# A change to a kernel

A Trainium2 kernel in Tile for eight cores. Each change is traced through the code before it is run; then its result is given, and at the end why.

## The inputs

From the reference program:

~~~python
D_MODEL = 1024
BATCH = 1
SEQ = 1024
DEPTH = 1
HEAD_DIM = 64
ROT_DIM = HEAD_DIM // 4
ROPE_THETA = 500000.0
NSA_HEADS = 8
NSA_KV_GROUPS = 2
NSA_HPG = NSA_HEADS // NSA_KV_GROUPS
CMP_BLOCK = 32
CMP_STRIDE = 16
CMP_HIDDEN = 256
SLC_BLOCK = 64
SLC_TOPK = 16
WINDOW = 512
NSA_QBLOCK = 64
FORCED_SCORE = 1e4
HGRN_HEADS = 4
HGRN_DK = 64
HGRN_DV = 64
HGRN_CHUNK = 64
MEM_HEADS = 4
MEM_TOKENS = 256
NSA_WIDTH = NSA_HEADS * HEAD_DIM
NSA_KV_WIDTH = NSA_KV_GROUPS * HEAD_DIM
HGRN_WIDTH = HGRN_HEADS * HGRN_DK
MEM_WIDTH = MEM_HEADS * HEAD_DIM
MIX_WIDTH = NSA_WIDTH + HGRN_WIDTH + MEM_WIDTH
IN_SIZES = (NSA_WIDTH, NSA_KV_WIDTH, NSA_KV_WIDTH, NSA_KV_WIDTH, NSA_KV_WIDTH, NSA_KV_WIDTH, NSA_KV_WIDTH,
            3 * NSA_HEADS, HGRN_WIDTH, HGRN_WIDTH, HGRN_WIDTH, HGRN_WIDTH, MEM_WIDTH)
IN_WIDTH = sum(IN_SIZES)
D_FF = 2816
EPS = 1e-6
MASK_VALUE = -1e30
kernel_name = "hybrid_nsa_hgrn2_memory_macaron"
~~~

## The kernel

This version passes the check below. Parts that the changes do not touch are left out, as marked.

~~~python
from contextlib import ExitStack
import numpy as np
import ml_dtypes
import concourse.bass as bass
from concourse import mybir
F32 = mybir.dt.float32
F16 = mybir.dt.float16
BF16 = mybir.dt.bfloat16
U16 = mybir.dt.uint16
ACT = mybir.ActivationFunctionType
ALU = mybir.AluOpType
AX = mybir.AxisListType
D = 1024
FF = 2816
EPS = 1e-6
ASC = 1.0 / 64.0
BIG = 60000.0
NEG = -1e30
GROUPS = [list(range(8))]
C_K, C_V, PW1 = 0, 256, 516
# ... lines 21 to 40 stand in the diff
    return {"ffn1_w_gate": (None, None, c), "ffn1_w_up": (None, None, c), "ffn1_w_down": (None, c, None)}
def _u16(a):
    a = np.ascontiguousarray(a)
    return a.view(np.uint16).reshape(a.shape[0], -1)
def _consts():
    i = np.arange(128)
    own = np.where(i[None, :] <= i[:, None], 0.0, NEG)
    far = np.where(i[None, :] > i[:, None], 0.0, NEG)
    masks = np.concatenate([np.eye(128), own, far, own.T, far.T], axis=1)
    masks = masks.astype(ml_dtypes.bfloat16)
    id16 = np.eye(128, dtype=np.float16)
    pos = np.arange(1024, dtype=np.float32)
    inv = (np.float32(500000.0) ** (-(np.arange(0, 16, 2, dtype=np.float32) / np.float32(16)))).astype(np.float32)
    ang = pos[:, None] * inv[None, :]
    c, sn = np.cos(ang), np.sin(ang)
    rope = np.concatenate([c, c, -sn, sn], axis=1).astype(np.float32)
    bm = np.zeros((8, 12 * 128), np.float16)
    for p in range(8):
        for r in range(8):
            if r >= p:
                bm[p, r * 128:(r + 1) * 128] = -BIG
# ... lines 62 to 73 left out
            sv[p, :, r] = float(r < p)
            sv[p, :, 8 + r] = 1.0 - float(r < p)
    hm = np.zeros((4, 128, 128), np.uint16)
    s, t = np.meshgrid(i, i, indexing="ij")
    for li, L in enumerate([64, 32, 16]):
        hm[li] = (s // (2 * L) == t // (2 * L)) & ((s // L) % 2 == 0) & ((t // L) % 2 == 1)
    hm[3] = (s // 16 == t // 16) & (s <= t)
    d16 = np.broadcast_to(np.eye(4, dtype=np.float32).reshape(1, 16), (128, 16))
    hm = np.ascontiguousarray(hm.transpose(1, 0, 2)).reshape(128, 512)
    fix = np.concatenate([_u16(id16), _u16(masks), hm, _u16(d16)], axis=1)
    own_t = np.concatenate([_u16(rope), _u16(cm), _u16(cmT.reshape(1024, 128)), _u16(sv.reshape(1024, 18))], axis=1)
    return dict(fix=fix, own=own_t, bm=bm)
def kernel(tc, ins, outs):
    nc = tc.nc
    es = ExitStack()
    with es:
        _body(tc, nc, ins, outs, es)
def _body(tc, nc, ins, outs, es):
    pid = nc.partition_id()
    C = {k: nc.inline_tensor(v, name="c_" + k) for k, v in _consts().items()}
    cp = es.enter_context(tc.sbuf_pool(name="const", bufs=1))
# ... lines 95 to 106 stand in the diff
            T.matmul(ps[:], zwm[:, 0:128], zwm[:], start=True, stop=True)
    es1 = ExitStack()
    ep = es1.enter_context(tc.sbuf_pool(name="early", bufs=1))
    fix = cp.tile([128, 1312], U16, name="fix")
    id16 = fix[:, 0:128].bitcast(F16)
    masks = fix[:, 128:768].bitcast(BF16)
    idb, m_own, m_far, m_ownT, m_farT = [masks[:, j * 128:(j + 1) * 128] for j in range(5)]
    hmk = fix[:, 768:1280].rearrange("p (a b) -> p a b", a=4)
    d16 = fix[:, 1280:1312].bitcast(F32).rearrange("p (h i) -> p h i", h=4)
    vecs = cp.tile([44, 128], BF16, name="vecs")
    hgain = cp.tile([128, 4, 64], BF16, name="hgains")
    xa = ep.tile([128, 8, D], BF16, name="xa", tag="xa")
    ownt = cp.tile([128, 64 + 192 + 36], U16, name="ownt")
    rope = ownt[:, 0:64].bitcast(F32)
    cmk = ownt[:, 64:128].bitcast(BF16)
    cmkT = ownt[0:64, 128:256].bitcast(BF16)
    svt = ownt[:, 256:292].bitcast(F32)
    xo = op.tile([128, D], BF16, name="xo")
    ksa = op.tile([128, 2, 8, 128], F16, name="ksa", tag="ksa")
    kwa = op.tile([128, 2, 5, 128], F16, name="kwa")
    def load_x(i, n):
# ... lines 128 to 162 left out
    def rstd_of(dst, ss, n):
        S.activation(dst, ss, ACT.Ln, bias=epsb[:dst.shape[0], 0:1], scale=1.0 / n)
        S.activation(dst, dst, ACT.Exp, scale=-0.5)
    def sumsq(dst, src, n):
        junk = a2.tile([128, D], F16, name="junk", bufs=1)
        S.activation(junk[:, :n], src, ACT.Square, accum_out=dst)
    def sumsq_v(dst, src, n):
        junk = a2.tile([128, D], BF16, name="junkv", tag="sq", bufs=1)
        V.tensor_tensor_reduce(out=junk[:, :n], in0=src, in1=src, scale=1.0, scalar=0.0, op0=ALU.mult, op1=ALU.add, accum_out=dst)
    hTa = ep.tile([128, 8, 8, 128], F16, name="hTa", tag="hTa")
# ... lines 173 to 181 left out
    def x_T(hf):
        sl = slice(4 * hf, 4 * hf + 4)
        for k in range(8):
            pt = bank([128, 4, 128])
# ... lines 186 to 192 left out
    aT1 = ep.tile([128, 3, 8, 128], F16, name="aT1")
    def up_mm(hf, fi):
        sl = slice(4 * hf, 4 * hf + 4)
        f0, fw = FT[fi]
        pg, pu = bank([128, 4, 128]), bank([128, 4, 128])
        for ps, tw in ((pg, wg), (pu, wu)):
            for k in range(8):
                T.matmul(ps[:fw], tw[:, k, f0:f0 + fw], hTa[:, k, sl, :], start=k == 0, stop=k == 7)
        return hf, fi, pg, pu
    def up_act(hf, fi, pg, pu):
        sl = slice(4 * hf, 4 * hf + 4)
        f0, fw = FT[fi]
        sg = a2.tile([128, 4, 128], F32, name="sg")
        S.activation(sg[:fw], pg[:fw], ACT.Silu)
        V.scalar_tensor_tensor(aT1[:fw, fi, sl, :], sg[:fw], ASC, pu[:fw], ALU.mult, ALU.mult)
    warm(20)
    x_stat(0)
    pv = bank([128, 8], BF16)
    T.transpose(pv[:], vecs[:8, :], idb[:8, :8])
    V.tensor_copy(gains[:, 0:8], pv[:])
# ... lines 213 to 219 stand in the diff
    S.preload_act_table_set("natural_log_exp_and_others")
    pv2 = bank([128, 36])
    T.matmul(pv2[:], vecs[:44, :], idb[:44, 8:44], start=True, stop=True)
    V.tensor_copy(gains[:, 8:44], pv2[:])
    for j in (0, 2):
        V.tensor_scalar(hgain[:, j, :], hgain[:, j, :], 0.125, None, ALU.mult)
    nc.scalar.dma_start(out=xo[:], in_=ins["x"][0][bass.ds(pid * 128, 128), :])
    nc.scalar.dma_start(out=ownt[:], in_=C["own"][bass.ds(pid * 128, 128), :])
    def chunk():
        return wp.tile([128, 8, 512], BF16, name="wchunk", tag="wchunk")
    def win_tile(c0, w):
        t = chunk()
        nc.sync.dma_start(out=t[:, :, :w], in_=ins["w_in"][0][:, c0:c0 + w].rearrange("(k p) f -> p k f", p=128))
        return t
    memc = chunk()[:].rearrange("p a b -> p (a b)")
    memx = memc[:, 0:2 * D].rearrange("p (k d) -> p k d", k=2)
    memh = memc[:, 2 * D:4 * D].bitcast(F16).rearrange("p (k t) -> p k t", k=8)
    nc.sync.dma_start(out=memx, in_=ins["mem"][0].rearrange("(k p) d -> p k d", p=128))
    w_mkv = chunk()
    w_mk, w_mv = w_mkv[:, :, 0:256], w_mkv[:, :, 256:512]
# ... lines 240 to 255 left out
    for t in (ksa, kwa):
        G.memset(t[64:128].rearrange("p a b c -> p (a b c)"), 0.0)
        G.memset(t[64:68].rearrange("p a b c -> p (a b c)"), 1.0)
# ... lines 259 to 262 left out
    qA = op.tile([128, 8, 128], F16, name="qA")
    qS = op.tile([128, 8, 128], F16, name="qS", tag="qS")
    qW = op.tile([128, 8, 128], F16, name="qW")
    for t in (qA, qS, qW):
        G.memset(t[64:128].rearrange("p a b -> p (a b)"), 0.0)
        G.memset(t[96:97].rearrange("p a b -> p (a b)"), BIG)
    vm = op.tile([128, 2, 4, 65], F16, name="vm")
    G.memset(vm[:, :, :, 64:65], 1.0)
    def scaled_T(src, r, mul, gcol, dst, ks, evac=("V", "A")):
        dg = a2.tile([128, 128], F16, name="dg")
        V.tensor_scalar(dg[:], id16, r, mul, ALU.mult, ALU.mult)
        plain_T(src, dg[:], gcol, dst, ks, evac)
    def plain_T(src, dg, gcol, dst, ks, evac=("V", "A")):
        ks = list(ks)
        for i in range(0, len(ks), 4):
            kk = ks[i:i + 4]
            n = len(kk)
            pt = bank([128, 4, 128])
# ... lines 281 to 287 left out
    def proj(wt, w, hT):
        ps = bank([128, 512])
# ... lines 290 to 292 left out
    def rope_to(dst, src, nh):
        t = a2.tile([128, 2, 8, 16], F32, name="ropet")
        bc = lambda a: a.unsqueeze(1).to_broadcast([128, nh, a.shape[1]])
# ... lines 296 to 299 left out
    def head_sq(srcs):
        sq = a2.tile([128, 8, 64], F32, name="sq", bufs=1)
        n = 0
        for s_ in srcs:
            m = s_.shape[1]
# ... lines 305 to 307 left out
    def head_fin(sq):
        n = sq.shape[1]
        ss = a2.tile([128, 8], F32, name="hss", bufs=4)
# ... lines 311 to 318 left out
        S.activation(dst, src, ACT.Relu, bias=c80[:, 0:1])
        S.activation(dst, dst, ACT.Exp, bias=c80[:, 0:1], scale=-1.0)
        S.activation(dst, dst, ACT.Ln, bias=one1[:, 0:1])
        S.activation(dst, dst, ACT.Exp, scale=-1.0)
# ... lines 323 to 349 left out
    def down(c0, w):
        pt = piece(part, c0, w)
        m = 512 // w
        for t in range(0, 8, m):
            po = bank([128, m, w])
# ... lines 355 to 359 left out
        with tc.collective(replica_groups=GROUPS, shared_outs=[rc], sems=1) as cc:
            (recv,) = cc.sems
            inc = cc.remote_dma_broadcast_einops(rc, pt, remote_sem=recv, rearrange="R p S f -> S p R f")
            cc.wait_inc(recv, inc, acquire=[rc])
    def x1_piece(i, c0, w):
        acc = bank([128, 512])
        rc = piece(rcv, c0, w)
        for r in range(8):
            T.matmul(acc[:, :w], id16, rc[:, r, :], start=r == 0, stop=r == 7)
        cs = slice(c0, c0 + w)
        V.scalar_tensor_tensor(x1[:, cs], acc[:, :w], 0.5 / ASC, xo[:, cs], ALU.mult, ALU.add)
        sumsq(ss1[:, i:i + 1], x1[:, cs], w)
        V.tensor_scalar(x1s[:, cs], x1[:, cs], ASC, None, ALU.mult)
    kmT = op.tile([64, 4, 256], F16, name="kmT")
    ssm = op.tile([128, 2], F32, name="ssm")
    for t in range(2):
        sumsq(ssm[:, t:t + 1], memx[:, t, :], D)
    rstd_of(ssm[:], ssm[:], D)
    down(*PIECES[0])
    for t in range(2):
        scaled_T(memx[:, t, :], ssm[:, t:t + 1], 1.0, 24, memh[:, :, t * 128:(t + 1) * 128], range(8))
# ... lines 381 to 387 stand in the diff
        return pk
    def mem_post(t, pk):
        sq = head_sq([pk[:, 0]])
        S.copy(vm[:, t, :, 0:64], pk[:, 1])
        kmf = a2.tile([128, 4, 64], F32, name="kmf")
        V.tensor_tensor(kmf[:], pk[:, 0], hg(3, 4), ALU.mult)
        rm = head_fin(sq)
        kmn = a2.tile([128, 4, 64], F16, name="kmn")
        V.tensor_tensor(kmn[:], kmf[:], bch(rm, 4), ALU.mult)
        return kmn
    def mem_T(t, kmn):
        ptm = bank([64, 4, 128], F16)
        for h in range(4):
            T.transpose(ptm[:, h, :], kmn[:, h, :], id16)
        S.copy(kmT[:, :, t * 128:(t + 1) * 128], ptm[:])
    lbt = op.tile([128, 4], F32, name="lbt")
    V.tensor_tensor(lbt[:, 0:2], gains[:, 40:42], gains[:, 42:44], ALU.subtract)
    sigmoid(lbt[:, 0:2], lbt[:, 0:2])
    V.tensor_scalar(lbt[:, 2:4], lbt[:, 0:2], -1.0, 1.0, ALU.mult, ALU.add)
    ppos = bank([128, 2, 16])
    for ai, a in enumerate("kv"):
# ... lines 409 to 412 left out
    kmn0 = mem_post(0, pk0)
    x1_piece(0, *PIECES[0])
    pk1 = mem_mm(1)
    x1_piece(1, *PIECES[1])
    x1_piece(2, *PIECES[2])
    es1.close()
    es2 = ExitStack()
    ap = es2.enter_context(tc.sbuf_pool(name="act", bufs=1, reuse_waits="tile"))
    def sum_rstd(ss, n, d):
        r = a2.tile([128, 1], F32, name="r1")
        V.tensor_reduce(r[:], ss[:, 0:n], AX.X, ALU.add)
        rstd_of(r[:], r[:], d)
        return r
    hT = ap.tile([128, 8, 128], F16, name="hT", tag="hT")
    r1 = sum_rstd(ss1, 3, D)
    mem_T(0, kmn0)
    warm(6)
    scaled_T(x1s, r1[:, 0:1], 1.0 / ASC, 8, hT, range(8))
    LAT, LATP = 0.14, 0.2
    ENG = {"V": V, "S": S, "G": G}
# ... lines 433 to 445 stand in the diff
        steps.append(dict(durs=durs, fn=fn, r=r.split(), w=w.split(), al=al, lat=lat, cols=int(durs["T"] * 1900) if cols is None and "T" in durs else cols))
# ... lines 447 to 462 stand in the diff
            st["fn"](ENG.get(e))
        assert len(seen) == len(steps)
    def cpy(e, dst, src):
        if e is S:
            S.copy(dst, src)
        else:
            e.tensor_copy(dst, src)
    def vw(key, h=None, parts=slice(0, 128), n=512, dt=F32):
        t = tl[key][parts]
        if len(t.shape) == 3:
            t = t.rearrange("p a b -> p (a b)")
        if dt != F32:
            t = t.bitcast(dt)
        t = t[:, :n]
        return t if h is None else t.rearrange("p (h d) -> p h d", h=h)
    def small(name, w):
        return ap.tile([128, w], F32, name=name)
    def step_proj(key, wt, w, dur):
        def f(e):
            for k in range(8):
                T.matmul(tl[key][:, :w], hT[:, k, :], wt[:, k, :w], start=k == 0, stop=k == 7)
# ... lines 484 to 491 left out
    G.memset(vpay[:, :, 64:65], 1.0)
    G.memset(ev1r[:, 0:4, :], 0)
# ... lines 494 to 503 left out
    op_("S", .2, lambda e: S.activation(vw("sqk", 8)[:, 0:2, :], kv3()[:, 4:6, :], ACT.Square), r="kv", w="sqk", al="sqk:s2")
    op_("V", .2, lambda e: V.tensor_tensor(kn[:, :, 0, :], kv3()[:, 4:6, :], hg(1, 2), ALU.mult), r="kv", w="kn0")
    step_proj("kw", w_kw, 280, 1.2)
    op_("S", .2, lambda e: S.activation(vw("sqk", 8)[:, 2:4, :], kw3()[:, 0:2, :], ACT.Square), r="kw sqk", w="sqk1")
    op_("V", .2, lambda e: V.tensor_tensor(kn[:, :, 1, :], kw3()[:, 0:2, :], hg(1, 2), ALU.mult), r="kw", w="kn1")
    op_("V", .34, lambda e: V.tensor_reduce(rk[:], vw("sqk", 8)[:, 0:4, :], AX.X, ALU.add), r="sqk sqk1", w="rk")
# ... lines 510 to 512 left out
    op_("V", .34, lambda e: V.tensor_tensor(kr[:], kn[:], rk[:].rearrange("p (b g) -> p g b", b=2).unsqueeze(3).to_broadcast([128, 2, 2, 64]), ALU.mult), r="kn rk kn0 kn1", w="kr")
# ... lines 514 to 517 left out
    op_("V", .2, lambda e: V.tensor_copy(kpay, vw("ptk", 2, n=256, dt=F16)), r="ptk", w="kpay")
# ... lines 519 to 525 left out
    op_("G", .2, f_ag1, r="kpay vp0 vp1", w="ev1", lat=3.7)
    op_("V", .14, lambda e: V.tensor_copy(ksa[0:64, :, 0, :], kpay[0:64]), r="kpay", w="ksao")
    op_("V", .14, lambda e: V.tensor_copy(kwa[0:64, :, 0, :], kpay[64:128]), r="kpay", w="kwao")
# ... lines 529 to 533 left out
    op_("S", .48, lambda e: S.activation(vw("sqq"), vw("qa"), ACT.Square), r="qa", w="sqq", al="sqq:s2")
    op_("V", .6, lambda e: V.tensor_tensor(qn_(), qa3(), hg(0, 8), ALU.mult), r="qa", w="qn", al="qn:s2")
    op_("V", .6, lambda e: V.tensor_reduce(rq[:], vw("sqq", 8), AX.X, ALU.add), r="sqq", w="rq")
    step_rstd(rq[:], "rq", 64)
    op_("V", .75, lambda e: rope_to(qn_(), qn_(), 8), r="qn", w="qn")
    op_("V", .6, lambda e: V.tensor_tensor(qr[:], qn_(), bch(rq[:], 8), ALU.mult), r="qn rq", w="qr")
# ... lines 540 to 543 left out
    for g in range(2):
        hs = slice(4 * g, 4 * g + 4)
        op_("SV", (.48, .34), lambda e, hs=hs: cpy(e, qA[0:64, hs, :], vw("ptq", 8, slice(0, 64), 1024, F16)[:, hs, :]), r="ptq", w="qA%d" % g)
    for g in range(2):
        hs = slice(4 * g, 4 * g + 4)
        op_("GV", (.55, .2), lambda e, hs=hs: cpy(e, qS[0:64, hs], qA[0:64, hs]), r="qA%d" % g, w="qS%d" % g)
        op_("GV", (.55, .2), lambda e, hs=hs: cpy(e, qW[0:64, hs], qA[0:64, hs]), r="qA%d" % g, w="qW%d" % g)
# ... lines 551 to 562 left out
    def f_hp(e):
        for ht in range(2):
            for ai in range(2):
                for k in range(16):
                    T.matmul(tl["hp"][:, 2 * ht + ai:2 * ht + ai + 1], w1["kv"[ai]][:, k, ht * 128:(ht + 1) * 128], posT[:, ai, k:k + 1], start=k == 0, stop=k == 15)
    op_("T", 1.6, f_hp, w="hp", al="hp", cols=64)
    hps = small("hps", 4)
    op_("SV", (.07, .07), lambda e: cpy(e, hps[:], tl["hp"][:, 0:4]), r="hp", w="hps")
# ... lines 571 to 577 left out
    op_("T", .9, lambda e: f_psT(e, 0), r="kca0 kca1", w="psT", al="psT", cols=512)
    op_("T", .9, lambda e: f_psT(e, 1), r="kca0 kca1", w="psT", cols=512)
    p2v = pay2[:, C_T:C_T + 128].rearrange("p (h b c) -> p h b c", h=2, b=2)
    psv = lambda: vw("psT", n=128).rearrange("p (h b c) -> p h b c", h=2, b=2)
    op_("V", .2, lambda e: V.tensor_tensor(p2v[:, :, 0, :].rearrange("p h (a c) -> p h a c", a=2), psv()[:, :, 0, :].rearrange("p h (a c) -> p h a c", a=2),
                                           hps[:].rearrange("p (h a) -> p h a", h=2).unsqueeze(3).to_broadcast([128, 2, 2, 16]), ALU.add), r="psT hps", w="p2t")
    op_("SV", (.13, .15), lambda e: cpy(e, p2v[:, :, 1, :], psv()[:, :, 1, :]), r="psT", w="p2u")
    fg = ap.tile([128, 2, 128], F32, name="fg")
    lf = ap.tile([128, 2, 128], F32, name="lf")
    kh = ap.tile([128, 2, 128], F32, name="kh")
    qh = ap.tile([128, 2, 128], F32, name="qh")
    E = ap.tile([128, 7, 256], F32, name="E", tag="E")
    Z = ap.tile([128, 7, 256], BF16, name="Z", tag="Z")
    vh = ap.tile([128, 4, 64], F16, name="vh")
    gh = ap.tile([128, 256], F32, name="gh")
    keT = ap.tile([128, 2, 128], BF16, name="keT")
    q2 = qh[:].rearrange("p a t -> p (a t)")
    k2 = kh[:].rearrange("p a t -> p (a t)")
    b = E[:, 5, :]
    def f_qf(e):
        for j in range(4):
            for k in range(8):
                T.matmul(vw("qf", 4)[:, j, :], w_qf[:, k, j * 128:(j + 1) * 128], hT[:, k, :], start=k == 0, stop=k == 7)
    op_("T", 2.15, f_qf, w="qf", al="qf")
    op_("S", .57, lambda e: S.activation(vw("sgf"), vw("qf"), ACT.Relu, bias=c80[:, 0:1]), r="qf", w="sgf", al="sgf:s2")
    op_("S", .52, lambda e: S.activation(vw("sgf"), vw("sgf"), ACT.Exp, bias=c80[:, 0:1], scale=-1.0), r="sgf", w="sgf")
    op_("S", .61, lambda e: S.activation(vw("sgf"), vw("sgf"), ACT.Ln, bias=one1[:, 0:1]), r="sgf", w="sgf")
    op_("S", .52, lambda e: S.activation(vw("sgf"), vw("sgf"), ACT.Exp, scale=-1.0), r="sgf", w="sgf")
# ... lines 606 to 612 stand in the diff
        for p in range(2):
            V.tensor_tensor_scan(E[:, 5, p * 128:(p + 1) * 128], ones[:], lf[:, p, :], 0.0, ALU.mult, ALU.add)
    op_("V", .64, f_scan, r="lf", w="E5")
    bvw = lambda L: b.rearrange("p (n l) -> p n l", l=L)
    op_("V", .34, lambda e: V.tensor_tensor(E[:, 6, :].rearrange("p (n l) -> p n l", l=128), bvw(128)[:, :, 127:128].to_broadcast([128, 2, 128]), bvw(128), ALU.subtract), r="E5", w="E6")
    Ex = lambda: vw("Ex", 2)
    op_("S", .52, lambda e: S.activation(Ex(), E[:, 5:7, :], ACT.Exp), r="E5 E6", w="Ex", al="Ex:s2")
    op_("VG", (.34, .68), lambda e: e.tensor_tensor(Z[:, 6, :], Ex()[:, 1, :], k2, ALU.mult), r="Ex kh", w="Z6")
    def f_pke(e):
        for p in range(2):
            T.transpose(vw("pke", 2, n=256, dt=BF16)[:, p, :], Z[:, 6, p * 128:(p + 1) * 128], idb)
    op_("T", .14, f_pke, r="Z6", w="pke", al="pke")
    op_("SV", (.26, .2), lambda e: cpy(e, keT[:], vw("pke", 2, n=256, dt=BF16)), r="pke", w="keT")
    step_proj("ig", w_ig, 512, 2.15)
    op_("SV", (.26, .34), lambda e: cpy(e, vh[:], vw("ig", n=256).rearrange("p (h d) -> p h d", d=64)), r="ig", w="vh")
    op_("SV", (.26, .34), lambda e: cpy(e, gh[:], vw("ig")[:, 256:512]), r="ig", w="gh")
    def f_pst(e):
        pst = vw("pst", 2, n=128)
        for hd in range(4):
            p, hh = hd // 2, hd % 2
            T.matmul(pst[hh * 64:hh * 64 + 64, p, :], keT[:, p, hh * 64:hh * 64 + 64], vh[:, hd, :], start=True, stop=True)
# ... lines 634 to 644 left out
    op_("G", .2, f_ag2, r="p2t p2u p2e p2s ev1", w="ev2", lat=3.6)
# ... lines 646 to 659 left out
    def load2(n, pool, tag):
        while n and len(tiles2) < len(pieces2):
# ... lines 662 to 680 left out
    step_sig(lambda: vw("sgg", n=256), lambda: gh[:], "sgg:s2", .4, "gh", "sgg")
    op_("GV", (.68, .34), lambda e: e.tensor_tensor(gh[:], gh[:], vw("sgg", n=256), ALU.mult), r="gh sgg", w="gh")
# ... lines 683 to 695 left out
    tl["pk1"] = pk1
    pkf = lambda c: pk1[:, c]
    op_("S", .26, lambda e: S.activation(vw("sqkm", 8)[:, 0:4, :], pkf(0), ACT.Square), r="pk1", w="sqkm", al="sqkm:s2")
    op_("SV", (.26, .34), lambda e: cpy(e, vm[:, 1, :, 0:64], pkf(1)), r="pk1", w="vm1")
    op_("V", .34, lambda e: V.tensor_tensor(kmf[:], pkf(0), hg(3, 4), ALU.mult), r="pk1", w="kmf")
    op_("V", .34, lambda e: V.tensor_reduce(rkm[:], vw("sqkm", 8)[:, 0:4, :], AX.X, ALU.add), r="sqkm", w="rkm")
# ... lines 702 to 711 left out
    op_("S", .26, lambda e: S.activation(vw("sqm", n=256), vw("qm", n=256), ACT.Square), r="qm", w="sqm", al="sqm:s2")
    op_("V", .34, lambda e: V.tensor_tensor(qmf[:], vw("qm", 4, n=256), hg(2, 4), ALU.mult), r="qm", w="qmf")
    op_("V", .34, lambda e: V.tensor_reduce(rqm[:], vw("sqm", 4, n=256), AX.X, ALU.add), r="sqm", w="rqm")
# ... lines 715 to 718 left out
    for hp in range(2):
# ... lines 720 to 724 left out
        op_("V", .6, lambda e, k=k, hp=hp: V.tensor_reduce(nmm[:, hp * 2:hp * 2 + 2], vw(k, 2), AX.X, ALU.max, negate=True), r=k, w="nmm%d" % hp)
        for j in range(2):
            op_("S", .36, lambda e, k=k, h=hp * 2 + j, j=j: S.activation(pm()[:, h, :], vw(k, 2)[:, j, :], ACT.Exp, bias=nmm[:, h:h + 1]), r=k + " nmm%d" % hp + (" pm" if hp + j else ""), w="pm" if hp + j == 0 else "pm%d" % (2 * hp + j), al="" if hp + j else "pm:s2")
# ... lines 728 to 731 left out
    op_("SV", (.9, .62), lambda e: cpy(e, pmT(), vw("ptp", 8, n=1024, dt=F16)), r="ptp", w="pmT", al="pmT:s2")
# ... lines 733 to 747 left out
    op_("V", .17, lambda e: V.tensor_scalar(dgm[:], id16, ssy[:, 1:2], None, ALU.mult), r="ssym", w="dgm")
# ... lines 749 to 754 left out
        op_("V", .17 * n, lambda e: V.tensor_tensor(mT[:, k0:k0 + n, :], vw(key, 4)[:, :n, :], gains[:, 32 + k0:32 + k0 + n].unsqueeze(2).to_broadcast([128, n, 128]), ALU.mult), r=key, w=w)
# ... lines 756 to 765 left out
    for g in range(2):
# ... lines 767 to 770 left out
        op_("G", .7, f_gw, r="ev1", w="kwa%d" % g)
        if g == 0:
            op_("G", .57, lambda e: cpy(e, vwin[:].rearrange("p r g d -> p r (g d)"), wsl[:, :, C_V + 130:C_V + 260]), r="ev1", w="vwin")
# ... lines 774 to 777 left out
    def step_masked(key, mask, g, kt, j0, dst, r, w):
        def f(e):
            ps = vw(key, 4)
            T.matmul(ps, idb, bc4(mask), start=True, stop=True)
            for j in range(4):
                T.matmul(ps[:, j, :], qA[:, g * 4 + j, :], kt[:, g, j0, :], start=False, stop=True, skip_group_check=True)
        op_("T", .55, f, r=r, w=key, al=key)
        op_("V", .6, lambda e: V.tensor_reduce(dst, vw(key, 4), AX.X, ALU.max), r=key, w=w)
# ... lines 786 to 794 left out
        key = "pn%d%d" % (g, br)
# ... lines 796 to 800 left out
    for g in range(2):
        step_masked("mo%d" % g, m_own, g, ksa, 0, mxs[:, g * 4:g * 4 + 4, 0], "qA%d ksao" % g, "mx%d0o" % g)
        for j in range(4):
            for c in range(2):
                h, n, key = g * 4 + j, (512, 384)[c], "ms%d%d%d" % (g, j, c)
                op_("T", (.27, .2)[c], lambda e, g=g, h=h, c=c, n=n, key=key: T.matmul(tl[key][:, :n], qA[:, h, :], ksa[:, g, 1 + 4 * c:1 + 4 * c + n // 128, :], start=True, stop=True),
                    r="qA%d ksa%d" % (g, g), w=key, al=key)
                op_("V", (.6, .47)[c], lambda e, h=h, c=c, n=n, key=key: V.tensor_reduce(mxs[:, h, 1 + c:2 + c], tl[key][:, :n], AX.X, ALU.max), r=key, w="mx%d0%d%d" % (g, j, c))
        step_fin(g, 0)
        step_masked("mf%d" % g, m_far, g, kwa, 4, mxw[:, g * 4:g * 4 + 4, 0], "qA%d kwa%d" % (g, g), "mx%d1o" % g)
        for j in range(4):
            h, key = g * 4 + j, "mw%d%d" % (g, j)
            def f_w(e, g=g, h=h, key=key):
                ps = vw(key, 4)
                T.matmul(ps, qA[:, h, :], kwa[:, g, 0:4, :], start=True, stop=True)
                T.matmul(ps[:, 0, :], idb, m_own, start=False, stop=True, skip_group_check=True)
            op_("T", .34, f_w, r="qA%d kwa%d kwao" % (g, g), w=key, al=key)
            op_("V", .6, lambda e, h=h, key=key: V.tensor_reduce(mxw[:, h, 1:2], tl[key][:], AX.X, ALU.max), r=key, w="mx%d1%d" % (g, j))
        step_fin(g, 1)
    oo = [[ap.tile([128, 4, 64], F32, name="oo%d%d" % (g, k)) for k in range(3)] for g in range(2)]
    for g in range(2):
        for br in range(2):
# ... lines 823 to 825 left out
            for j in range(nt):
                u = "%d%d%d" % (g, br, j)
                mask = m_ownT if j == 0 else (m_farT if (br == 1 and j == 4) else None)
                def f_sc(e, g=g, j=j, u=u, mask=mask, kt=kt, qt=qt):
                    ps = vw("sc" + u, 4)
                    if mask is not None:
                        T.matmul(ps, idb, bc4(mask), start=True, stop=False)
                    T.matmul(ps, kt[:, g, j, :], qt[:, g * 4:g * 4 + 4, :], start=mask is None, stop=True)
                op_("T", .27 if mask is None else .54, f_sc, r=qk + " " + kk, w="sc%s unit" % u, al="sc%s P%s:P" % (u, u))
                op_("S", .48, lambda e, u=u: S.activation(tl["P" + u][:], vw("sc" + u, 4), ACT.Exp), r="sc" + u, w="P" + u)
                def f_pv(e, g=g, br=br, j=j, u=u, po=po, nt=nt):
                    o = vw(po, 4, n=260)
                    for h in range(4):
                        T.matmul(o[:, h, :], tl["P" + u][:, h, :], (vsl, vwn)[br](g, j), start=j == 0 and h == 0, stop=j == nt - 1, skip_group_check=True)
                op_("T", .14, f_pv, r="P" + u + " ev1", w=po, al=po if j == 0 else "")
            def f_fin(e, g=g, br=br, po=po):
                ls = a2.tile([128, 4], F32, name="ls", bufs=4)
# ... lines 843 to 850 left out
    op_("V", .34, lambda e: V.scalar_tensor_tensor(qh[:], vw("sgf", 4)[:, 0:2, :], 0.125, vw("qf", 4)[:, 0:2, :], ALU.mult, ALU.mult), r="sgf qf", w="qh")
    for li, L in enumerate([64, 32, 16]):
        op_("GV", (.57, .34), lambda e, li=li, L=L: e.tensor_tensor(E[:, li, :].rearrange("p (n l) -> p n l", l=2 * L), bvw(2 * L),
                                                          bvw(2 * L)[:, :, L - 1:L].to_broadcast([128, 128 // L, 2 * L]), ALU.subtract), r="E5", w="E%d" % li)
    op_("GV", (.57, .34), lambda e: e.tensor_tensor(E[:, 3, :].rearrange("p (n l) -> p n l", l=16), bvw(16), bvw(16)[:, :, 7:8].to_broadcast([128, 16, 16]), ALU.subtract), r="E5", w="E3")
    op_("VG", (.2, .45), lambda e: e.tensor_scalar(E[:, 4, :], E[:, 3, :], -1.0, None, ALU.mult), r="E3", w="E4")
    op_("S", .72, lambda e: S.activation(E[:, 0:3, :], E[:, 0:3, :], ACT.Abs), r="E0 E1 E2", w="EA")
    op_("S", .72, lambda e: S.activation(E[:, 0:3, :], E[:, 0:3, :], ACT.Exp, scale=-1.0), r="EA", w="EA")
    op_("S", .5, lambda e: S.activation(E[:, 3:5, :], E[:, 3:5, :], ACT.Exp), r="E3 E4", w="EB")
    for li, L in enumerate([64, 32, 16]):
        for half, src, sk in ((0, k2, "kh"), (1, q2, "qh")):
            hv = lambda a, half=half, L=L: a.rearrange("p (n h l) -> p n h l", h=2, l=L)[:, :, half, :]
            op_("GV", (.41, .2), lambda e, li=li, src=src, hv=hv: e.tensor_tensor(hv(Z[:, li, :]), hv(E[:, li, :]), hv(src), ALU.mult), r="EA " + sk, w="Z%d%d" % (li, half))
    op_("GV", (.68, .34), lambda e: e.tensor_tensor(Z[:, 3, :], E[:, 3, :], q2, ALU.mult), r="EB qh", w="Z3")
    op_("GV", (.68, .34), lambda e: e.tensor_tensor(Z[:, 4, :], E[:, 4, :], k2, ALU.mult), r="EB kh", w="Z4")
    op_("GV", (.68, .34), lambda e: e.tensor_tensor(Z[:, 5, :], Ex()[:, 0, :], q2, ALU.mult), r="Ex qh", w="Z5")
    for hh in range(2):
        r_ = slice(hh * 64, hh * 64 + 64)
        def f_pA(e, hh=hh, r_=r_):
            pA = vw("pA%d" % hh, 2, n=256)
            T.matmul(tl["pA%d" % hh][:, 0:256], id16, zer[:, 0:256], start=True, stop=True)
            for p in range(2):
                for li, L in enumerate([64, 32, 16]):
                    for n in range(64 // L):
                        s0 = 2 * L * n
# ... lines 876 to 882 stand in the diff
                T.matmul(vw("pD%d" % hh, 2, n=256)[:, p, :], Z[r_, 4, c], Z[r_, 3, c], start=True, stop=True)
        op_("T", .14, f_pD, r="Z3 Z4", w="pD%d" % hh, al="pD%d" % hh, cols=128)
        op_("SV", (.26, .34), lambda e, hh=hh: cpy(e, ATv[:, :, hh, :], vw("pA%d" % hh, 2, n=256)), r="pA%d" % hh, w="AT%d" % hh)
        op_("V", .34, lambda e, hh=hh: V.copy_predicated(ATv[:, :, hh, :], hmk[:, 3:4, :].to_broadcast([128, 2, 128]), vw("pD%d" % hh, 2, n=256)), r="pD%d" % hh, w="AT%d" % hh)
    sev = ev2[:, :, C_S:C_S + 260].bitcast(F32)
    wsuf = ap.tile([128, 8, 2], F32, name="wsuf")
    decm = ap.tile([128, 8, 2], F32, name="decm")
    stb = ap.tile([128, 2, 64], BF16, name="stb")
    smk = ap.tile([128, 7, 128], BF16, name="smk")
    def f_st(e):
        e.tensor_tensor(decm[:], sev[:, :, 128:130], svt[:, 0:8].unsqueeze(2).to_broadcast([128, 8, 2]), ALU.mult)
        e.tensor_tensor(decm[:], decm[:], svt[:, 8:16].unsqueeze(2).to_broadcast([128, 8, 2]), ALU.add)
        e.memset(wsuf[:, 6, :], 1.0)
        for r in range(5, -1, -1):
            e.tensor_tensor(wsuf[:, r, :], wsuf[:, r + 1, :], decm[:, r + 1, :], ALU.mult)
        e.tensor_tensor(wsuf[:, 0:7, :], wsuf[:, 0:7, :], svt[:, 0:7].unsqueeze(2).to_broadcast([128, 7, 2]), ALU.mult)
    op_("G", 2.3, f_st, r="ev2", w="wsuf")
    for p in range(2):
        op_("GV", (.9, .5), lambda e, p=p: e.tensor_tensor(smk[:, :, p * 64:p * 64 + 64], sev[:, 0:7, p * 64:p * 64 + 64], wsuf[:, 0:7, p:p + 1].to_broadcast([128, 7, 64]), ALU.mult), r="wsuf ev2", w="smk%d" % p)
    def f_st2(e):
        for r in range(7):
            T.matmul(tl["st"][:, 0:128], idb, smk[:, r, :], start=r == 0, stop=r == 6)
    op_("T", .5, f_st2, r="smk0 smk1", w="st", al="st")
    op_("SV", (.16, .2), lambda e: cpy(e, stb[:].rearrange("p a b -> p (a b)"), tl["st"][:, 0:128]), r="st", w="stb")
# ... lines 907 to 910 left out
    for hh in range(2):
        def f_poi(e, hh=hh):
            r_ = slice(hh * 64, hh * 64 + 64)
            for p in range(2):
                T.matmul(vw("poi%d" % hh, 2, n=128)[:, p, :], Z[r_, 5, p * 128:(p + 1) * 128], stb[r_, p, :], start=True, stop=True)
        op_("T", .08, f_poi, r="Z5 stb", w="poi%d" % hh, al="poi%d" % hh, cols=64)
    ohi = ap.tile([128, 4, 64], F32, name="ohi")
    oh = ap.tile([128, 4, 64], F32, name="oh")
    roh = small("roh", 4)
    for hh in range(2):
        op_("SV", (.16, .2), lambda e, hh=hh: cpy(e, ohi[:].rearrange("t (p h) v -> t p h v", h=2)[:, :, hh, :], vw("poi%d" % hh, 2, n=128)), r="poi%d" % hh, w="ohi%d" % hh)
    op_("V", .34, lambda e: V.tensor_tensor(oh[:], vw("poh", 4, n=256), ohi[:], ALU.add), r="poh ohi0 ohi1", w="oh")
    op_("S", .26, lambda e: S.activation(vw("sqo", 8)[:, 0:4, :], oh[:], ACT.Square), r="oh", w="sqo", al="sqo:s2")
    op_("V", .34, lambda e: V.tensor_reduce(roh[:], vw("sqo", 8)[:, 0:4, :], AX.X, ALU.add), r="sqo", w="roh")
    step_rstd(roh[:], "roh", 64)
    op_("GV", (.68, .34), lambda e: e.tensor_tensor(gh[:], gh[:], oh[:].rearrange("p a b -> p (a b)"), ALU.mult), r="gh oh", w="gh")
    op_("VG", (.34, .68), lambda e: e.tensor_tensor(mixh[:, 512:768].rearrange("p (a b) -> p a b", b=64), gh[:].rearrange("p (a b) -> p a b", b=64), bch(roh[:], 4), ALU.mult), r="gh roh", w="mixg")
    step_mT("pmx45", (4, 5), id16, "mixg", "mT45")
    hid16 = ap.tile([128, 2, 4, 64], F16, name="hid16")
    hid = lambda: vw("hid").rearrange("p (h j n) -> p h j n", h=2, j=4)
    def f_hid(e, ht):
        eT = ev2[:, :, C_T:C_T + 128].rearrange("p r (h b j n) -> p r h b j n", h=2, b=2, j=4)
        hv = hid()[:, ht].rearrange("p j (r n) -> p j r n", n=8)
        ea = eT[:, :, ht, 0].rearrange("p r j n -> p j r n")
        eb = eT[:, :, ht, 1].rearrange("p r j n -> p j r n")
        e.tensor_tensor(hv[:, :, :, 0:7], ea[:, :, :, 0:7], eb[:, :, :, 1:8], ALU.add)
        e.tensor_tensor(hv[:, :, 0:7, 7], ea[:, :, 0:7, 7], eb[:, :, 1:8, 0], ALU.add)
# ... lines 938 to 944 stand in the diff
    op_("V", .6, lambda e: V.tensor_tensor(hid16[:].rearrange("p h j n -> p (h j n)"), vw("hid"), vw("hidc"), ALU.mult), r="hid hid0 hidc", w="hid16")
    vc = ap.tile([64, 2, 65], F16, name="vc")
    G.memset(vc[:, :, 64:65], 1.0)
    kcT = ap.tile([64, 2, 64], F16, name="kcT")
    sqc = ap.tile([64, 2, 64], F32, name="sqc")
    kcf = ap.tile([64, 2, 64], F32, name="kcf")
    ssc = ap.tile([64, 2], F32, name="ssc")
    kcn = ap.tile([64, 2, 64], F16, name="kcn")
    h64 = slice(0, 64)
    def f_pc(e):
        for j in range(4):
            for ht in range(2):
                T.matmul(vw("pc", 4, h64, 256)[:, j, :], hid16[:, ht, j, :], w2["kv"[j // 2]][:, ht, :], start=ht == 0, stop=ht == 1)
    op_("T", .28, f_pc, r="hid16", w="pc", al="pc")
    op_("S", .16, lambda e: S.activation(sqc[:], vw("pc", 4, h64, 256)[:, 0:2, :], ACT.Square), r="pc", w="sqc")
    op_("SV", (.16, .2), lambda e: cpy(e, vc[:, :, 0:64], vw("pc", 4, h64, 256)[:, 2:4, :]), r="pc", w="vc")
    op_("V", .2, lambda e: V.tensor_reduce(ssc[:], sqc[:], AX.X, ALU.add), r="sqc", w="ssc")
    op_("V", .2, lambda e: V.tensor_tensor(kcf[:], vw("pc", 4, h64, 256)[:, 0:2, :], hgain[0:64, 1:2, :].to_broadcast([64, 2, 64]), ALU.mult), r="pc", w="kcf")
    step_rstd(ssc[:], "ssc", 64)
    op_("V", .2, lambda e: V.tensor_tensor(kcn[:], kcf[:], ssc[:].unsqueeze(2).to_broadcast([64, 2, 64]), ALU.mult), r="kcf ssc", w="kcn")
# ... lines 965 to 967 left out
    op_("T", .14, f_kcT, r="kcn", w="ptkc", al="ptkc", cols=64)
    op_("SV", (.16, .16), lambda e: cpy(e, kcT[:], vw("ptkc", 2, h64, 128, F16)), r="ptkc", w="kcT")
    def f_psc(e):
        psc = vw("psc", 8)
        T.matmul(psc, idb, cmk.unsqueeze(1).to_broadcast([128, 8, 64]), start=True, stop=True)
        for h in range(8):
            T.matmul(psc[:, h, :], qA[0:64, h, :], kcT[:, h // 4, :], start=False, stop=True, skip_group_check=True)
    op_("T", .6, f_psc, r="qA0 qA1 kcT", w="psc", al="psc", cols=768)
    mc = small("mc", 8)
    nmzc = ap.tile([128, 8, 4], F16, name="nmzc")
    nrow = lambda: vw("nrow", 8, slice(0, 4), 1024, F16)
    def f_mc(e):
        V.tensor_reduce(mc[:], vw("psc", 8), AX.X, ALU.max, negate=True)
        for g in range(2):
            V.scalar_tensor_tensor(nmzc[:, 4 * g:4 * g + 4, :], mc[:, 4 * g:4 * g + 4].unsqueeze(2).to_broadcast([128, 4, 4]), BIG, d16, ALU.min, ALU.mult)
    op_("V", .92, f_mc, r="psc", w="nmzc")
    for g in range(2):
        key = "pnc%d" % g
        def f_pn(e, g=g, key=key):
            for h in range(4):
                T.matmul(vw(key, 4, slice(0, 4))[:, h, :], nmzc[:, 4 * g + h, :], id16, start=True, stop=True)
        op_("T", .3, f_pn, r="nmzc", w=key, al=key)
        op_("SV", (.48, .6), lambda e, g=g, key=key: cpy(e, nrow()[:, 4 * g:4 * g + 4, :], vw(key, 4, slice(0, 4))), r=key + (" nrow" if g else ""), w="nrow1" if g else "nrow", al="" if g else "nrow:s2")
        def f_cp(e, g=g):
            ps = vw("cs%d" % g, 4, h64)
# ... lines 993 to 999 stand in the diff
                T.matmul(vw("co%d" % g, 4, n=260)[:, h, :], tl["cP%d" % g][0:64, h, :], vc[:, g, :], start=True, stop=True)
        op_("T", .14, f_co, r="cP%d vc" % g, w="co%d" % g, al="co%d" % g, cols=130)
        def f_cf(e, g=g):
            ls = a2.tile([128, 4], F32, name="ls", bufs=4)
            o = vw("co%d" % g, 4, n=260)
            V.tensor_scalar(ls[:], o[:, :, 64], 1e-30, None, ALU.max)
            V.reciprocal(ls[:], ls[:])
            fc = facs[:, 0, g * 4:g * 4 + 4]
            V.tensor_tensor(fc, ls[:], gates[:, g * 4:g * 4 + 4, 0], ALU.mult)
            V.tensor_tensor(oo[g][0][:], o[:, :, 0:64], fc.unsqueeze(2).to_broadcast([128, 4, 64]), ALU.mult)
        op_("V", 1.0, f_cf, r="co%d gf" % g, w="oo%d0" % g)
    x2, x2s, ss2 = x1, x1s, ss1
    rn = small("rn", 1)
    for g in range(2):
        op_("GV", (.68, .34), lambda e, g=g: e.tensor_tensor(oo[g][0][:], oo[g][0][:], oo[g][1][:], ALU.add), r="oo%d0 oo%d1" % (g, g), w="oo%d0" % g)
        op_("VG", (.34, .68), lambda e, g=g: e.tensor_tensor(mixh[:, g * 256:g * 256 + 256].rearrange("p (h d) -> p h d", d=64), oo[g][0][:], oo[g][2][:], ALU.add), r="oo%d0 oo%d2" % (g, g), w="mix%d" % g)
        op_("S", .4, lambda e, g=g: sumsq(ssn[:, g:g + 1], mixh[:, g * 256:g * 256 + 256], 256), r="mix%d" % g, w="ssn%d" % g)
        step_mT("pmx%d" % g, (2 * g, 2 * g + 1), id16, "mix%d" % g, "mT%d" % g)
    op_("V", .08, lambda e: V.tensor_reduce(rn[:], ssn[:], AX.X, ALU.add), r="ssn0 ssn1", w="rn")
    step_rstd(rn[:], "rn", 512)
    op_("Q", .01, f_late, r="ev2", w="late")
    def f_mm(e, key, ks, c, first, last):
        for i, k in enumerate(ks):
            T.matmul(tl[key][:], mT[:, k, :], w_o[c][:, k, :], start=first and i == 0, stop=last and i == len(ks) - 1)
    for c in range(2):
        cs = slice(c * 512, c * 512 + 512)
        op_("T", 1.08, lambda e, c=c: f_mm(e, "pr%d" % c, (6, 7, 4, 5), c, True, True), r="mT67 mT45 late", w="pr%d" % c, al="pr%d" % c)
        op_("V", .6, lambda e, c=c, cs=cs: V.tensor_tensor(x2[:, cs], tl["pr%d" % c][:], x1[:, cs], ALU.add), r="pr%d" % c, w="x2%d" % c)
# ... lines 1028 to 1030 left out
    for c in range(2):
        cs = slice(c * 512, c * 512 + 512)
        op_("V", .6, lambda e, c=c, cs=cs: V.scalar_tensor_tensor(x2[:, cs], tl["pq%d" % c][:], rn[:, 0:1], x2[:, cs], ALU.mult, ALU.add), r="pq%d rn x2%d" % (c, c), w="x2%d" % c)
        op_("S", .6, lambda e, c=c, cs=cs: sumsq(ss2[:, c:c + 1], x2[:, cs], 512), r="x2%d" % c, w="ss2%d" % c)
        op_("V", .34, lambda e, cs=cs: V.tensor_scalar(x2s[:, cs], x2[:, cs], ASC, None, ALU.mult), r="x2%d" % c, w="x2s%d" % c)
# ... lines 1036 to 1038 left out
    wp2 = es.enter_context(tc.sbuf_pool(name="wff2", bufs=8, reuse_waits="tile"))
# ... lines 1040 to 1046 left out
    for gi, n in enumerate((4, 4, 4, 4, 4, 2)):
        tg, tu = tiles2[2 * gi], tiles2[2 * gi + 1]
        pg, pu = bank([128, 4, 128]), bank([128, 4, 128])
# ... lines 1050 to 1053 left out
        sg = a2.tile([128, 4, 128], F32, name="sg")
# ... lines 1055 to 1057 left out
    for pi, (c0, w) in enumerate([(0, 256), (256, 256), (512, 256), (768, 128), (896, 128)]):
        po = bank([128, 512])
# ... lines 1060 to 1063 left out
        ya = wp.tile([128, 8, 512], BF16, name="wchunk", tag="wchunk")[:].rearrange("p a b -> p (a b)")[:, 0:8 * w].rearrange("p (r f) -> p r f", f=w)
# ... lines 1065 to 1071 left out
~~~

## The check

Each version is built for the chip and then run in the instruction-level simulator with its race detector on. The run must end, and the outputs must be finite and agree with the reference within bounds. A version can fail by a data race, a semaphore race, a deadlock, NaN or inf, wrong values, a read of memory that it has not written, or a refusal by the build. The simulator fills memory that was never written with NaN and refuses most reads of bytes that still belong to an earlier tile. Tile gives a tile its slot at its first write; tiles of one tag take their slots in the order in which the code first writes them, while other ready work may be reordered; a deadlock over slots is found when the kernel is built.

## Change 1, to the kernel above

~~~diff
--- before.py
+++ after.py
@@ -21,20 +21,22 @@
 C_T, C_S, PW2 = 0, 128, 388
 FS = FF // 8
 PLAN = """
-    76V 75S 3T 74S 77V 78S 0T 13V 64S 79V 65S 5V 66S 67S 68S 43T 2V 32S 1S 31V 12S 4S 33S 8V 6V 7S 17T 44S 9V 45S 46S 10T 34T 47S 19V
-    80T 37T 36S 11V 35S 48V 14G 18S 15V 50V 261V 49S 20V 57T 38S 51V 21S 22V 264G 265G 262V 23V 82T 263G 59S 266V 58S 52V 267S 109G
-    106V 24T 53S 84V 107G 39T 25V 83S 278V 69S 108G 28V 132T 268S 27V 110G 85V 40T 133V 70S 271G 86S 54V 123T 272G 119T 42S 41V 269S
-    55T 270G 124V 115T 127T 56S 275G 120V 125T 71S 60T 277G 113T 116V 61S 62S 111T 72S 114V 63G 273G 26S 121T 112V 117T 87G 161T 166T
-    118V 29G 88T 122V 73G 147T 89S 167V 153T+256 274G 159T 148V 30G 279T 276G 160V 283T 347Q 281S 126V 287G 151T 162V 285S 157T 145T
-    128V 158V 284T 155T 280T 129V 149T 286V 305G 150V 130T+512 146V 131S 288G 282V 179T+1216 152V 289G 182T 180S 16V 292T 156V 185T
-    183S 140T 306G 154V 134T 186S 172T 141V 174T 307G 135V 138T 290T 173V 308S 170T 291S 163V 188T 309S 294T 171V 136T 296S 189S 137V
-    164T+320 191T 310S 175V 194T 181T 192S 184T 311V 187T 197T 195S 200T 139V 190T 198S 193T 312T 81V 165S 196T 199T 142V 293T 90T
-    314S 295V 313S 143T 201S 316V 91V 94T 144S 168T 315V 202T 92S 95V 204T 317S 203V 207T 93S 210T 96S 213T 318V 97S 216T 297V 214S
-    169V 98T 217S 301V 319T 220T 298S 176V 320S 299V 205S 177T 99V 321T 221S 178S 206T 100T 322V 222T 208S 223T 226T 211S 209T 101V
-    329T 224S 229T 323T 227S 225T 212T 324V 230S 215T 218T 228T 232T 102S 219V 231T 325T 330V 233S 235T 326S 103V 238T 234T 236S 104T
-    327T 331T 105V 239S 328V 300S 241T 237T 332S 240T 302G 245T 335V 242S 333T 336V 248T 246S 251T 334V 249S 338T 247T 254T 252S 257T
-    339V 255S 250T 243T 303T 258S 253T 244V 256T 352T 337S 304V 259T 340G 354T 260V 350T 341V 342S 343T 348T 351V 344V 345V 355T 346S
-    349V 353T 359V 356V 360S 361V 357S 358V
+    76V 75S 3T/0 74S/0 77V 78S 0T/1 13V 64S 5V 65S 79V 66S 67S 68S 17T/2 2V 1S/1 31V 32S 4S 33S 8V 6V 12V 7S 43T/3 19V/2 18S/3 9V 22V
+    20V 10T/4 80T/5 44S/4 11V 34T/6 81V 37T/7 14G 21S 35V 36V 45S 23V 46S 15V 16V 24T/0 38S 47S 39T/1 25V 26S 48V 27G 111T/2 29V 49S
+    30G 50V 28V 57T/4 112V 108G 261V 106G 51V 109G 52V 113T/5 263V 59S 125T/6 114V 53S/5 115T/7 265G 127T/0 149T/2 69S/6 126V 157T/3
+    278G 161T/5 61S 58S 40T 128V 70S 264G 150V 71S 117T/6 107G 116V 42S 151T/4 72S 119T/0 118V 54G 121T/2 138T/7 120V 140T/6 266G 139V
+    55T/0 110G 269S 152V 134T+384/7 56S 262G 168T/0 41V 135V 277G 166T/4 267S 141V 60T/1 276G 174T/7 62S 268S 122V 170T/1 63G 280T/6
+    175V 136T/2 273G 171V 272G 132T/7 274G 137V 123T/1 270G 133V 275G 82T+256/2 124V 271G 142V 279T/7 129V 83S/0 84V 287G 347Q 143T/1
+    85V 281S 130T/2 144S 305V/1 283T/7 131S 282V 172T/1 86S 162V 179T/20 285S 173V 182T/61 306G 180S 185T/52 158V 188T/73 183S 181T/1
+    169V 191T/24 289G 189S 194T/35 307V/3 184T 284T/6 192S 159T/0 167V 288G 145T/7 308S 160V 155T/2 195S 87G 147T/4 286V 309S 153T/0
+    197T/30 156V 200T/61 186S 154V 88T/2 310S 292T/5 148V 187T 190T 89S 193T 196T 176V 204T/02 201S 146V 177T/4 198S 207T/23 311V
+    210T/64 205S 199T 163V 202T 211S 312T/7 178V 164T/3 208S 213T/05 203V 216T/60 314S 313S 165S 94T/4 316V 290T/2 315V 214S 95V
+    220T/11 317S 73V 291S 90T/7 217S 318V 294T/3 293T/0 319T/2 91V 221S 206T/6 209T 212T 295S 320V 215T 92S/2 296V 218T 321T/1 219V
+    97S 223T/02 96S 226T/23 322V 93S 229T/34 224S 232T/65 235T/40 297V 233S 98T/7 301V 298S/4 329T/1 227S 99V/5 323T/0 230S 222T/5
+    225T 324V/0 238T/61 236S 100T/2 299V 228T 239S 231T 234T 101V 237T 325T/72 300S 330V 102S 302V 240T 331T/33 326S 103V 327T/0
+    104T/4 332S 241T/64 328V 245T/25 242S 333T/1 248T/70 246S 105V 335G 243T 251T/31 334V 249S 254T/62 247T/0 252S 336G 257T/43 244V
+    255S 250T 303T/2 338T/7 258S 253T 256T 304V 340G 337S 339V 259T 348T/1 260V 352T/3 341V 349V 342S 343T/6 350T/5 344V 345V 346S
+    353T 351V 354T/4 356V 355T 358V 357S 359V 361V 360S
 """
 def input_shard_spec():
     c = ("core_a", "core_b", "hbm")
@@ -95,12 +97,18 @@
     wp = es.enter_context(tc.sbuf_pool(name="wff", bufs=9))
     op = es.enter_context(tc.sbuf_pool(name="outer", bufs=1))
     a2 = es.enter_context(tc.sbuf_pool(name="act2", bufs=2))
-    pb = es.enter_context(tc.psum_pool(name="pb", bufs=8))
+    pb = es.enter_context(tc.psum_pool(name="pb", bufs=1))
     V, S, G, T = nc.vector, nc.scalar, nc.gpsimd, nc.tensor
     E_ = mybir.EngineType
     es.enter_context(tc.manual_schedule(engines={E_.PE, E_.Activation, E_.DVE, E_.Pool, E_.SP}))
-    def bank(shape, dt=F32):
-        return pb.tile(shape, dt, name="bank", tag="bank")
+    turn, held = [0], set()
+    def bank(shape, dt=F32, k=None):
+        if k is None:
+            turn[0] += 1
+            while turn[0] % 8 in held:
+                turn[0] += 1
+            k = turn[0] % 8
+        return pb.tile(shape, dt, name="bank", tag="bank%d" % k, bufs=1)
     def warm(n, ps=None):
         ps = bank([128, 512]) if ps is None else ps
         for _ in range(n):
@@ -213,7 +221,9 @@
     x_T(0)
     x_stat(1)
     m0 = up_mm(0, 0)
+    held.update(((turn[0] - 1) % 8, turn[0] % 8))
     x_T(1)
+    held.clear()
     up_act(*m0)
     for hf, fi in ((0, 1), (0, 2), (1, 0), (1, 1), (1, 2)):
         up_act(*up_mm(hf, fi))
@@ -381,7 +391,7 @@
     down(*PIECES[1])
     down(*PIECES[2])
     def mem_mm(t):
-        pk = bank([128, 2, 4, 64])
+        pk = bank([128, 2, 4, 64], k=(None, 7)[t])
         for c, wt in enumerate((w_mk, w_mv)):
             for k in range(8):
                 T.matmul(pk[:, c].rearrange("p a b -> p (a b)"), memh[:, k, t * 128:(t + 1) * 128], wt[:, k, :], start=k == 0, stop=k == 7)
@@ -433,13 +443,13 @@
     steps, tl = [], {}
     s2bufs = 7
     CAP = {"bank": 8, "s2": s2bufs, "P": 6}
-    def newtile(key, pool):
+    def newtile(key, pool, slot):
         if pool == "bank":
-            tl[key] = bank([128, 512])
+            tl[key] = bank([128, 512], k=slot)
         elif pool == "P":
-            tl[key] = a2.tile([128, 4, 128], F16, name="P", tag="P", bufs=CAP["P"])
+            tl[key] = a2.tile([128, 4, 128], F16, name="P", tag="P%d" % slot, bufs=1)
         else:
-            tl[key] = ap.tile([128, 512], F32, name="s2", tag="s2", bufs=s2bufs)
+            tl[key] = ap.tile([128, 512], F32, name="s2", tag="s2%d" % slot, bufs=1)
     def op_(eng, dur, fn, r="", w="", al="", lat=0.0, cols=None):
         durs = dict(zip(eng, dur)) if isinstance(dur, tuple) else {eng: dur}
         al = [tuple(a.split(":")) if ":" in a else (a, "bank") for a in al.split()]
@@ -447,16 +457,16 @@
     def run_steps(plan):
         seen = set()
         for tok in plan.split():
+            tok, _, slots = tok.partition("/")
             tok, _, cols = tok.partition("+")
-            i, e = int(tok[:-1]), tok[-1]
+            i, e, cols = int(tok[:-1]), tok[-1], int(cols or 0)
             st = steps[i]
             assert e in st["durs"] and i not in seen
             seen.add(i)
-            for k, p in st["al"]:
-                newtile(k, p)
-            cols = int(cols or 0)
+            for (k, p), x in zip(st["al"], slots):
+                newtile(k, p, int(x))
+            fresh = st["al"] and st["al"][0][1] == "bank"
             while cols > 0:
-                fresh = st["al"] and st["al"][0][1] == "bank"
                 n = min(cols, 512 if fresh else 256)
                 T.matmul(tl[st["al"][0][0] if fresh else st["w"][0]][:, :n], zwm[:, 0:128], zwm[:, :n], start=fresh, stop=True, skip_group_check=True)
                 cols -= n
@@ -606,7 +616,7 @@
     def f_fg(e):
         for p in range(2):
             V.tensor_scalar(fg[:, p, :], vw("sgf", 4)[:, 2 + p, :], lbt[:, 2 + p:3 + p], lbt[:, p:p + 1], ALU.mult, ALU.add)
-    op_("V", .26, f_fg, r="sgf", w="fg")
+    op_("V", .5, f_fg, r="sgf", w="fg")
     op_("S", .31, lambda e: S.activation(lf[:], fg[:], ACT.Ln), r="fg", w="lf")
     op_("V", .2, lambda e: V.tensor_scalar(kh[:], fg[:], -1.0, 1.0, ALU.mult, ALU.add), r="fg", w="kh")
     def f_scan(e):
@@ -876,7 +886,7 @@
                         c = p * 128 + s0
                         T.matmul(pA[s0:s0 + L, p, s0 + L:s0 + 2 * L], Z[r_, li, c:c + L], Z[r_, li, c + L:c + 2 * L],
                                  start=False, stop=True, skip_group_check=True)
-        op_("T", .8, f_pA, r="Z00 Z01 Z10 Z11 Z20 Z21", w="pA%d" % hh, al="pA%d" % hh, cols=440)
+        op_("T", .6, f_pA, r="Z00 Z01 Z10 Z11 Z20 Z21", w="pA%d" % hh, al="pA%d" % hh, cols=440)
         def f_pD(e, hh=hh, r_=r_):
             for p in range(2):
                 c = slice(p * 128, p * 128 + 128)
@@ -938,7 +948,7 @@
         e.tensor_copy(hv[:, :, 7, 7], ea[:, :, 7, 7])
     op_("GV", (1.0, .6), lambda e: f_hid(e, 0), r="ev2", w="hid0", al="hid:s2")
     op_("GV", (1.0, .6), lambda e: f_hid(e, 1), r="ev2 hid0", w="hid")
-    op_("GV", (.7, .34), lambda e: e.tensor_scalar(vw("hidc"), vw("hid"), -80.0, None, ALU.max), r="hid hid0", w="hidc", al="hidc:s2")
+    op_("GV", (1.45, .34), lambda e: e.tensor_scalar(vw("hidc"), vw("hid"), -80.0, None, ALU.max), r="hid hid0", w="hidc", al="hidc:s2")
     op_("S", .52, lambda e: S.activation(vw("hidc"), vw("hidc"), ACT.Exp, scale=-1.0), r="hidc", w="hidc")
     op_("S", .61, lambda e: S.activation(vw("hidc"), vw("hidc"), ACT.Ln, bias=one1[:, 0:1]), r="hidc", w="hidc")
     op_("S", .52, lambda e: S.activation(vw("hidc"), vw("hidc"), ACT.Exp, scale=-1.0), r="hidc", w="hidc")
@@ -993,7 +1003,7 @@
             T.matmul(ps, idb[0:64, 0:64], cmkT.unsqueeze(1).to_broadcast([64, 4, 128]), start=True, stop=False)
             T.matmul(ps, kcT[:, g, :], qA[0:64, 4 * g:4 * g + 4, :], start=False, stop=False)
             T.matmul(ps, on4[:], nrow()[:, 4 * g:4 * g + 4, :], start=False, stop=True)
-        op_("T", .8, f_cp, r="kcT qA%d nrow%s" % (g, " nrow1" if g else ""), w="cs%d" % g, al="cs%d cP%d:P" % (g, g), cols=530)
+        op_("T", 1.0, f_cp, r="kcT qA%d nrow%s" % (g, " nrow1" if g else ""), w="cs%d" % g, al="cs%d cP%d:P" % (g, g), cols=530)
         op_("S", .48, lambda e, g=g: S.activation(tl["cP%d" % g][0:64], vw("cs%d" % g, 4, h64), ACT.Exp), r="cs%d" % g, w="cP%d" % g)
         def f_co(e, g=g):
             for h in range(4):
~~~

### Trace

1. Hunks in order.
- PLAN: new order and new engines for some steps. Each allocating token gains "/slots".
- `pb` becomes bufs=1. `bank` uses tags `bank0`..`bank7`, chosen by `turn` or by `k`, skipping `held`.
- Two banks are held over `x_T(1)`.
- `mem_mm(1)` takes bank 7.
- `newtile` takes a slot: tags `bank%d`, `P%d`, `s2%d`, one buffer each.
- `run_steps` parses "/" and hoists `fresh`.
- Four duration numbers change.

2. Space. Eight bank tags of one buffer are 8 × 2 KiB, the same eight PSUM banks as before. The plan's s2 slots run 0 to 6 (74S/0, 1S/1, 19V/2, 18S/3, 44S/4, 53S/5, 69S/6), and its P slots 0 to 5 (179T/20 to 194T/35). Seven s2 and six P buffers equal the old counts.

3. Failure condition. With one buffer per tag, a new tile's first write waits for the last access of the old one. If that access is written later in the code and waits for the new write or for work held up behind it, the build meets a cycle. The test is therefore whether every last reader precedes the next owner in plan order.

4. Before the steps, counting `turn` on the printed calls: `warm(20)` 1, `pv` 2, `x_T(0)` up to 10, `m0` takes 11 and 12, banks 3 and 4. Those are held. `x_T(1)` uses 13..18 (banks 5,6,7,0,1,2), skips 19 and 20, then uses 21 and 22. Without the hold, turn 19 would take bank 3 while `up_act(*m0)` still had to read it; `held` closes this. Clearing before `up_act` is safe, since it allocates no bank and reads before the next `up_mm`.

5. Does the rotation hit bank 7 while `pk1` lives into the steps? Five `up_mm` pairs bring 32 and `pv2` 33. The `down` calls use 8w/512 banks each, 16 if the pieces total 1024 columns (`PIECES` is left out). The two `scaled_T(memx...)` calls use 4, giving 53. `mem_mm(0)`, `ppos` and `x1_piece(0)` reach 56, bank 0. Then come x1 pieces 57 and 58, `mem_T` 59, `warm(6)` 60, `scaled_T` 61 and 62: banks 1 to 6. Bank 7 is not reached. Its previous tenant is turn 55, `ppos` or `pk0`. `mem_post(0, pk0)` is written before `mem_mm(1)`; the read of `ppos` is left out.

6. `pk1` in the plan. Counting numbers back from printed steps, 74S, 75S and 76V read it, and all three stand before 37T/7. This closes.

7. Early banks. kw is 3T/0 and kv is 0T/1; readers 4S, 5V, 13V and 1S, 2V, 12V precede 24T/0 and 39T/1. qa 17T/2 has readers 18S and 19V before 111T/2. qf 43T/3 has a late reader, 261V (`qh`), before 157T/3. psT 39T/1 is read by 41V and 42S, before 60T/1.

8. Middle of the plan, bank by bank (tenant, reader, next).
- Bank 7: 115/116V, 138/139V, 134/135V, 174/175V, 132/133V, 279/281S, 283/285S, 188/189S, 145/146V, then `pc` 312, with 313S, 314S and 316V before 90T/7. 93S, the last `psm0` read, precedes 98T/7; 99V precedes 325T/72.
- Bank 6: 125/126V, 117/118V, 140/141V, 280/282V, 182/183S, 284/286V, 200/201S, 210/211S, 216/217S, then `po` 206, whose 219V precedes 232T/65.
- Bank 5: 161/162V, 185/186S, 292 (`poh`) read by 297V, then 222T/5, whose 244V precedes 350T/5.
- Bank 2: 111, 149, 121, 136, 82, 130, 179, 191, 155, 88, 207, 290, 319, 226, 100, 245, 303; the readers 150V, 122V, 137V, 83S/84V, 131S, 180S, 192S, 156V, 89S, 208S, 291S, 320V, 227S, 101V and 246S each fall before the successor.

9. Remaining banks.
- Bank 0: 120V before 55T, 56S before 168T, 169V before 159T, 160V before 153T, 154V before 204T, 205S before 213T, 214S before 293T, 295S before 223T, 224S before 323T, 324V before 327T, 328V before 247T.
- Bank 1: 62S, 171V, 124V, 144S, 173V, 203V, 221S, 322V, 330V, 334V stand in order before 170, 123, 143, 172, 181, 220, 321, 329, 333, 348.
- Bank 3: 158V, 195S, 198S, 165S, 296V, 230S, 332S, 252S precede 194, 197, 164, 294, 229, 331, 251, 352.
- Bank 4: 152V, 167V, 148V, 178V, 97S, 236S, 105V, 258S precede 166, 147, 177, 94, 235, 104, 257, 354 after each earlier tenant.

10. P slots. P0: 179 read by 181T, then 197; 199T before 216; 218T before 235; 237T before 248. P2: 187T before 204, 206T before 223, 225T before 325, and `co0` at 327T before 254T/62. P3: 333T before 257T/43. The other P slots step the same way; 222T and 225T precede 238T/61 and 325T/72.

11. s2 slots. 77V precedes 83S/0, and 85V precedes `nrow` 324V/0. 23V, the last `qn` use, precedes `pm` 92S/2. 20V precedes 307V/3. `sgf` ends at 261V, before 298S/4. `Ex` is read by 54G and 278G before 99V/5.

12. Could the new order read a value before it is written? 14G follows 11V, 12V, 13V; 63G follows 41V, 42S, 61S, 62S; 279T follows Z writes 270G to 275G; 292T follows 282V and 286V; 325T follows 320V and 324V; 327T follows 326S; 341V follows 260V; 348T follows 105V, 304V and 347Q; 353T follows 344V. No early read appears. On Pool, 63G stands before 287G, so a wait on the second gather does not block its own send.

13. Engine choices. Printed steps allow theirs (54 "VG", 266 "VG", 307 "GV", 330 "SV"). Those for 106G, 35V, 36V, 12V, 87G and 178V are left out. No Pool choice with a printed PSUM operand is seen; Pool has no route to PSUM in the Trainium skill's PSUM page.

14. Padding such as 134T+384/7 parses "/" then "+". `fresh` is true only with a bank allocation, and every "+" token has one. The filler writes the new tile, and the step's first matmul restarts it with `start=True`.

15. After the steps `turn` resumes at 63, and every step's reader is already written. The changed durations are estimates with no operand in them.

16. The riskiest new access is `pk1` in bank 7 across the rotating allocations; `k=(None, 7)[t]` with the turn count 57 to 62 closes it on the printed lines. No fault follows from them, so a pass is forecast, with hidden engine lists and `PIECES` as the residue.

Verdict before the run: it passes the check (chance of passing: 90 in 100).

### Result

The version passed the check.

## Why change 1 passed

A near version deadlocked:

~~~text
concourse.bass_interp.DeadlockException: Deadlock detected!
Tile bank_332 (needed by I-333, InstMatmult from kernel.py::193) is waiting for a slot of tag 'bank3' of pool 'pb' (bufs=1); all of that tag's slots are held by bank_278.
Tile rcv_514 (needed by I-564, InstRemoteDMABroadcastHostgenTriggerAnt from kernel.py::366) is waiting for a slot of tag 'hTa' of pool 'early' (bufs=1); all of that tag's slots are held by hTa_169.
[cut]
~~~

From that version to this one:

~~~diff
--- before.py
+++ after.py
@@ -102,8 +102,10 @@
     E_ = mybir.EngineType
     es.enter_context(tc.manual_schedule(engines={E_.PE, E_.Activation, E_.DVE, E_.Pool, E_.SP}))
-    turn = [0]
+    turn, held = [0], set()
     def bank(shape, dt=F32, k=None):
         if k is None:
             turn[0] += 1
+            while turn[0] % 8 in held:
+                turn[0] += 1
             k = turn[0] % 8
         return pb.tile(shape, dt, name="bank", tag="bank%d" % k, bufs=1)
@@ -220,5 +222,7 @@
     x_stat(1)
     m0 = up_mm(0, 0)
+    held.update(((turn[0] - 1) % 8, turn[0] % 8))
     x_T(1)
+    held.clear()
     up_act(*m0)
     for hf, fi in ((0, 1), (0, 2), (1, 0), (1, 1), (1, 2)):
~~~

The tightest place is `x_T(1)`, written between `m0 = up_mm(0, 0)` and `up_act(*m0)`. The two accumulators of `m0` must keep their banks until `up_act` reads them, while `x_T(1)` makes eight more allocations.

On the printed calls `m0` takes turns 11 and 12, banks 3 and 4. `held.update(...)` reserves both, and `while turn[0] % 8 in held` makes `x_T(1)` use banks 5, 6, 7, 0, 1, 2, 5, 6.

The near version lacks those lines. There the seventh bank of `x_T(1)` is turn 19, bank 3. Its message matches: `bank_332` waits for tag `'bank3'`, held by `bank_278`. By this count the holder is the `pg` of `m0`, whose reader `up_act(*m0)` is written later. The first write of the new tile needs a release that comes only after it in the written order, `manual_schedule` keeps that order on every engine, and the read that would release the bank stands behind work that the blocked write holds up, so Tile finds a cycle. That one-slot rule comes from the section on the check and from the message. The wait of `rcv_514` for `hTa` is likely a consequence: `hTa` stays in use while the transposes are blocked.

In the kernel before the change, one tag with `bufs=8` shared the banks. The steps' explicit slots carry the same demand, and the owners checked have their last printed reader before the next owner in `PLAN`.

The trace in hindsight. The forecast was right. Step 4 decided it: its turns 11 and 12, its skipped 19 and 20 and its collision at turn 19 recount correctly, and the near version's `'bank3'` agrees. 

Step 5 rests on the left-out `PIECES` and the left-out call that makes `pk0`. Step 4 assumes that the left-out body of `x_stat` allocates no bank. Step 13 leaves several engine lists open. Of the two padded steps of step 14, 134T is by the step count the first `f_w`, whose printed first matmul has `start=True`; the line that makes 82T is left out. The pass settles these for the build and the simulator only; no chip run is shown.

To carry over. When a shared PSUM tag with several buffers becomes single-buffer tags handed out in rotation, count the allocations written between each tile's first write and its last reader, and check that none lands on the bank still in use.
